# A change to a kernel

A Trainium2 kernel in raw Bass. Each change is traced through the code before it is run; then its result is given, and at the end why.

## The inputs

From the reference program:

~~~python
D_MODEL = 1024
BATCH = 1
SEQ = 256
DEPTH = 1
D_MIX = D_MODEL
HG_WIDTH = D_MIX // 2
HG_DK = 128
HG_DV = 128
HG_HEADS = HG_WIDTH // HG_DV
HG_CHUNK = 64
NSA_WIDTH = D_MIX - HG_WIDTH
NSA_DH = 64
NSA_HEADS = NSA_WIDTH // NSA_DH
NSA_KV_HEADS = 2
NSA_GROUP = NSA_HEADS // NSA_KV_HEADS
CMP_LEN = 32
CMP_STRIDE = 16
SLC_LEN = 64
SLC_TOPK = 16
WIN = 512
Q_BLOCK = 128
PLE_DIM = 256
PEER_HEADS = 8
PEER_NKEYS = 128
PEER_N = PEER_NKEYS * PEER_NKEYS
PEER_DKEY = 256
PEER_TOPK = 16
PEER_TOKEN_BLOCK = 128
EPS = 1e-6
KV_WIDTH = NSA_KV_HEADS * NSA_DH
SPLIT_SIZES = (HG_WIDTH, HG_WIDTH, HG_WIDTH, HG_WIDTH, NSA_WIDTH,
               KV_WIDTH, KV_WIDTH, KV_WIDTH, KV_WIDTH, KV_WIDTH, KV_WIDTH, 3 * NSA_HEADS)
SPLIT_POINTS = tuple(int(v) for v in np.cumsum(SPLIT_SIZES)[:-1])
D_IN = int(sum(SPLIT_SIZES))
DEPTH_2 = 2
GRID_W = 64
CTX_LEN = 256
N_MIXERS = 4
HEAD_DIM = 64
ROPE_THETA = 10000.0
NA_HEADS = 16
NA_WIN_H = 8
NA_WIN_W = 16
GQA_HEADS = 16
SWA_HEADS = 16
def setup_inputs(seed=0):
    out = dict(first_inputs(seed))
    for name, value in second_inputs(seed + 1).items():
        if name != "x":
            out[name + "_2"] = value
    return out
def setup_inputs(seed=0):
    import zlib
    import numpy as np
    out = dict(_drawn_inputs(seed))
    spreads = {}
    factors = {'hg_lb_logits': 5.987,
     'hg_out_norm': 4.235,
     'nsa_q_norm': 3.884,
     'nsa_k_norm': 4.191,
     'cmp_pe': 2.918,
     'nsa_out_norm': 3.095,
     'ffn_norm': 2.823,
     'ple_gate_norm': 8.0,
     'ada_b_2': 3.045,
     'norm_mix_2': 8.0,
     'norm_ffn_2': 8.0,
     'norm_final_2': 2.718,
     'na_rpb_2': 8.0,
     'gqa_q_gain_2': 8.0,
     'gqa_k_gain_2': 8.0}
    for name, (base, spread) in spreads.items():
        noise = np.random.default_rng([zlib.crc32(name.encode()), seed]).standard_normal(out[name].shape)
        drawn = base * np.exp(spread * noise) if base else spread * noise
        out[name] = __import__('jax').numpy.asarray(drawn.astype(out[name].dtype))
    for name, factor in factors.items():
        out[name] = (out[name] * factor).astype(out[name].dtype)
    return out
~~~

## The kernel

This version passes the check below. Parts that the changes do not touch are left out, as marked.

~~~python
from contextlib import ExitStack
import numpy as np
import concourse.bass as bass
from concourse import mybir
F32 = mybir.dt.float32
F32R = mybir.dt.float32r
I32 = mybir.dt.int32
U32 = mybir.dt.uint32
ACT = mybir.ActivationFunctionType
ALU = mybir.AluOpType
AX = mybir.AxisListType
P = 128
D = 1024
C = D // P
T = 256
TB = T // P
TC = 256
# ... lines 18 to 24 left out
CMP_LEN, CMP_STRIDE = 32, 16
N_CMP = (T - CMP_LEN) // CMP_STRIDE + 1
# ... lines 27 to 31 left out
HEADS, DH = 16, 64
# ... lines 33 to 36 left out
N_MOD = 6
LAYERS = 2
# ... lines 39 to 46 stand in the diff
NSA_ORDER = [h for c in range(NSA_G) for h in (c, NSA_G + c)]
GQA_ORDER = [h for k in (0, 2) for c in range(4) for h in (4 * k + c, 4 * k + 4 + c)]
# ... lines 49 to 85 left out
    half = DH // 2
    inv = (1.0 / (np.float32(ROPE_THETA) ** (np.arange(0, half, 2, dtype=np.float32) / np.float32(half)))).astype(np.float32)
# ... lines 88 to 90 left out
    t["cos"] = np.tile(np.cos(ang), (2, 1))
    t["sin"] = np.tile(np.sin(ang), (2, 1))
# ... lines 93 to 97 left out
    def __init__(self, handle):
        self.h, self.base = handle, 0
    def at(self, n):
        return self.base + n
    def advance(self, n):
        self.base += n
def build(nc, dr):
    ctx = ExitStack()
    with ctx:
        def sem(name):
            return ctx.enter_context(nc.semaphore(name))
        def signal(name):
            return Signal(sem(name))
# ... lines 111 to 119 left out
        eps = ctx.enter_context(nc.sbuf_tensor("eps", [P, 1], F32))
        mod = ctx.enter_context(nc.sbuf_tensor("mod", [P, LAYERS, N_MOD * C, 2], F32))
        gs1 = ctx.enter_context(nc.sbuf_tensor("gs1", [P, LAYERS, C, 2], F32))
        gs2 = ctx.enter_context(nc.sbuf_tensor("gs2", [P, LAYERS, C, 2], F32))
        tokens = ctx.enter_context(ExitStack())
        hT = tokens.enter_context(nc.sbuf_tensor("hT", [P, C, T], F32, side="right"))
        ps = ctx.enter_context(nc.psum_tensor("ps", [P, 8, 512], F32))
        def v(name, i=0, n=1):
            return vec[:, VEC_AT[name] + i:VEC_AT[name] + i + n]
        def k(name, a=0, b=None):
            w = dict(CONSTS)[name]
            return kon[:, CONST_AT[name] + a:CONST_AT[name] + (w if b is None else b)]
# ... lines 132 to 136 left out
        dve_evacuated = signal("dve_evacuated")
        squares_done = signal("squares_done")
        sums_done = signal("sums_done")
        root_done = signal("root_done")
        rstd_done = signal("rstd_done")
        scaled_done = signal("scaled_done")
        rounded_done = signal("rounded_done")
        parted_done = signal("parted_done")
        dve_squares = signal("dve_squares")
        pairs_done = signal("pairs_done")
        ada_out = signal("ada_out")
        out_stored = sem("out_stored")
        pieces = []
        count = {True: 0, False: 0}
# ... lines 151 to 161 left out
        def add_lot():
            lot = len(at_ada)
            at_ada.append(add_pieces("ada_t", False, 4 * ADA[lot - 1] if lot else 0, 4 * ADA[lot]))
        top_pe = sem("top_pe_step")
# ... lines 166 to 171 stand in the diff
        at_wout = add_pieces("w_out_t")
# ... lines 173 to 178 left out
        at_plew = add_pieces("ple_gate_t")
        at_qkv = [None] * LAYERS
        at_o = [None] * LAYERS
# ... lines 182 to 220 left out
        class Parted:
            def __init__(self, src, parts, chunks):
                self.src, self.parts, self.chunks = src, parts, chunks
            def buffers(self, own):
                pass
            def act(self, act, before):
                for c in range(self.chunks):
                    before(c)
                    act.activation(self.parts[0][:, c, :], self.src[:, c, :], ACT.Copy).then_inc(rounded_done.h, 1)
            def pe(self, pe):
                pass
            def dve(self, dve, before):
                for c in range(self.chunks):
                    before(c)
                    dve.wait_ge(rounded_done.h, rounded_done.at(c + 1))
                    dve.tensor_tensor(self.parts[1][:, c, :], self.src[:, c, :], self.parts[0][:, c, :].bitcast(F32),
                                      ALU.subtract).then_inc(parted_done.h, 1)
            def end(self):
# ... lines 239 to 263 stand in the diff
                    act.activation(self.rstd[:, :], self.root[:, :], ACT.Exp, scale=-0.5).then_inc(rstd_done.h, 1)
                if self.parts:
                    for c in range(C):
                        before(c)
                        act.wait_ge(scaled_done.h, scaled_done.at(c + 1))
                        for s in range(self.segs):
                            t = self.segment(s)
                            kind, add = (ACT.Copy, {}) if self.shift is None else (ACT.Identity, {"bias": self.shift(c, s)})
# ... lines 272 to 287 stand in the diff
                        dve.wait_ge(squares_done.h, squares_done.at(c))
                        dve.wait_ge(dve_squares.h, dve_squares.at(c))
# ... lines 290 to 294 left out
                for c in range(C + 1):
# ... lines 296 to 301 left out
                    if self.parts and c >= 1:
                        before(c - 1)
                        dve.wait_ge(rounded_done.h, rounded_done.at(c))
                        for s in range(self.segs):
# ... lines 306 to 309 left out
                            else:
                                ins = dve.scalar_tensor_tensor(out=low, in0=x[:, c - 1, t], scalar=self.shift(c - 1, s), in1=high,
# ... lines 312 to 320 stand in the diff
        def products(pe, place, stationary, moving, start, stop):
            (wh, wl), (xh, xl) = stationary, moving
# ... lines 323 to 329 stand in the diff
                for j in jobs:
# ... lines 331 to 343 left out
            with ExitStack() as own, nc.Block() as block:
# ... lines 345 to 347 left out
                def _(sp):
                    if sync:
                        sync(sp)
                    loads(sp, at + RAW)
                @block.tensor
                def _(pe):
# ... lines 354 to 357 left out
                    for t, (n_pc, per, width, jobs) in enumerate(tiles):
# ... lines 359 to 367 left out
                        for g in range(g0, g0 + n_pc):
# ... lines 369 to 371 left out
                            for i in range(per):
# ... lines 373 to 376 left out
                                for j, (kind, a, b, _, _) in enumerate(jobs):
                                    if kind == "wide":
                                        w, y = [v_[:, i, a:a + P] for v_ in wp], [v_[:, c, b] for v_ in x]
                                    else:
# ... lines 381 to 386 stand in the diff
                        g0, _ = spans[t]
                        act.wait_ge(piece_used, pieces[g0 + tiles[t][0] - 1][3] + 1)
# ... lines 389 to 394 stand in the diff
                        before.act(act, lambda c: [split_hi(act, g) for g in of_first(c)])
# ... lines 396 to 405 left out
                def _(dve):
# ... lines 407 to 416 left out
                    for t, (n_pc, _, _, _) in enumerate(tiles):
                        for i in range(n_pc):
                            if spans[t][0] + i >= split_upto[0] and not (before and t == 0):
                                split_lo(dve, spans[t][0] + i)
                            if t >= 1 and i == min(1, n_pc - 1):
# ... lines 422 to 433 stand in the diff
            return [(4, 2, 512, [("wide", j * P, slice(x0, x0 + w), *out(4 * t + j)) for j in range(4)]) for t in range(n // 4)]
        def copied(n, dst, scale=None):
            if n % 2 == 0:
                return (lambda act, place: act.activation(dst, place, ACT.Copy, scale=1.0 if scale is None else scale)), None
            if scale is None:
                return None, lambda dve, place: dve.tensor_copy(dst, place)
            return None, lambda dve, place: dve.tensor_scalar(dst, place, scale, None, ALU.mult)
        def head_norm_stage(x, n, gain, lot=None, logs=False):
# ... lines 442 to 448 left out
                def _(sp):
                    if lot is not None:
                        loads(sp, lot_end(lot) + RAW)
# ... lines 452 to 463 left out
                def _(pe):
                    pe.wait_ge(squares_done.h, squares_done.at(1))
                    for g in range(groups):
                        mm = pe.matmul(ps[:, g, :], k("ones64"), sq[:, g * 512:g * 512 + 512], start=True, stop=True)
                    mm.then_inc(sums_done.h, 1)
                    if lot is not None:
                        ada_lot_pe(pe, lot, 4)
                @block.vector
                def _(dve):
                    if not logs:
                        dve.wait_ge(root_done.h, root_done.at(1))
                        dve.reciprocal(flat_rstd, sq[:, :]).then_inc(rstd_done.h, 1)
                    dve.wait_ge(rstd_done.h, rstd_done.at(1))
                    for c in range(n):
                        dve.scalar_tensor_tensor(out=x[:, c, :], in0=x[:, c, :], scalar=gain(c), in1=rstd[:, c, :],
                                                 op0=ALU.mult, op1=ALU.mult)
# ... lines 480 to 488 left out
        def lot_end(lot):
            a, b = lot_tiles(lot)
            return at_ada[lot] + 4 * (b - a)
# ... lines 492 to 524 left out
        def ada_lot_pe(pe, lot, bank0):
            for t in range(*lot_tiles(lot)):
                ada_tile_pe(pe, t, lot, bank0)
        def ada_lot_act(act, lot, bank0):
            for t in range(*lot_tiles(lot)):
                ada_tile_act(act, t, lot, bank0)
# ... lines 531 to 535 left out
        aH = [mixer.enter_context(nc.sbuf_tensor(n, [P, C, T], F32R)) for n in ("aT_hi", "aT_lo")]
# ... lines 537 to 541 left out
        mixT = mb("mixT", [P, C, T])
# ... lines 543 to 549 left out
            def _(sp):
                sp.dma_start(hT[:, :, :], dr["x_t"]).then_inc(start_loaded, 16)
                sp.dma_start(vec[:, :], dr["vecs"]).then_inc(start_loaded, 16)
                sp.dma_start(kon[:, :], dr["consts"]).then_inc(start_loaded, 16)
                loads(sp, RAW)
                sp.dma_start(mkon[:, :], dr["mix_consts"]).then_inc(mix_loaded, 16)
                sp.dma_start(cmp_pe[:, :, :], dr["cmp_pe_t"]).then_inc(mix_loaded, 16)
                sp.dma_start(cmp_w2[:, :, :], dr["cmp_w2_t"]).then_inc(mix_loaded, 16)
            @block.vector
            def _(dve):
                dve.memset(eps[:, :], EPS)
                dve.wait_ge(start_loaded, 48)
# ... lines 562 to 569 left out
        with ExitStack() as own, nc.Block() as block:
            def ob(name, shape):
                return own.enter_context(nc.sbuf_tensor(name, shape, F32))
# ... lines 573 to 588 left out
            def _(act):
# ... lines 590 to 608 left out
                for b in range(TB):
                    act.wait_ge(hg_pe, 8 + b)
                    act.activation(osq[:, b, :], ps[:, b, :], ACT.Square).then_inc(hg_act, 1)
# ... lines 612 to 617 stand in the diff
                dve.tensor_scalar(v("gqa_q"), v("gqa_q"), DH ** -0.5, None, ALU.mult)
# ... lines 619 to 662 left out
                for b in range(TB):
                    for h in range(4):
                        o = slice(h * P, h * P + P)
                        dve.scalar_tensor_tensor(out=on[:, h, b * P:b * P + P], in0=ps[:, b, o], scalar=v("hg_out", h), in1=rstd[:, b, o],
                                                 op0=ALU.mult, op1=ALU.mult).then_inc(hg_dve, 1)
                dve.wait_ge(hg_dve, 37)
# ... lines 669 to 675 stand in the diff
                ada_lot_pe(pe, HG_LOT, 4)
# ... lines 677 to 696 left out
                for b in range(TB):
# ... lines 698 to 707 left out
                    mm.then_inc(hg_pe, 1)
                pe.wait_ge(hg_act, 13)
# ... lines 710 to 716 stand in the diff
        gates = mb("gates", [P, TB, 3 * NSA_HEADS])
        cmp_act, cmp_dve, cmp_pe_step = sem("cmp_act_step"), sem("cmp_dve_step"), sem("cmp_pe_step")
        with ExitStack() as own, nc.Block() as block:
            win = own.enter_context(nc.sbuf_tensor("win", [P, 2, CMP_LEN, N_CMP], F32))
# ... lines 721 to 726 left out
            def _(sp):
                loads(sp, lot_end(CMP_LOT) + RAW)
# ... lines 729 to 783 left out
        scores_done, biased, max_done = signal("scores_done"), signal("biased"), signal("max_done")
        exp_done, probs_done, turned = signal("exp_done"), signal("probs_done"), signal("turned")
        turned_out, attended, attended_out = signal("turned_out"), signal("attended"), signal("attended_out")
        probs_link, output_hi = signal("probs_link"), signal("output_hi")
        with ExitStack() as own, nc.Block() as block:
            def ob(name, shape):
                return own.enter_context(nc.sbuf_tensor(name, shape, F32))
# ... lines 791 to 901 left out
        for s, n in ((scores_done, 1), (biased, 2), (max_done, 1), (exp_done, 3), (probs_link, 4), (probs_done, 1),
                     (turned, 1), (turned_out, 1), (attended, 1), (attended_out, 1)):
            s.advance(n * N)
# ... lines 905 to 916 stand in the diff
            def ob(name, shape, dt=F32):
# ... lines 918 to 924 stand in the diff
# ... lines 925 to 936 left out
                def _(sp):
                    loads(sp, at_experts + RAW)
# ... lines 939 to 1215 left out
        split_upto[0] = after_experts + len(ahead(after_experts))
# ... lines 1217 to 1223 stand in the diff
            ada_row.append(own.enter_context(nc.sbuf_tensor("ada_row2", [2, 2, 512], F32, side="right")))
# ... lines 1225 to 1227 left out
            p_loaded, ple_step = sem("p_loaded"), sem("ple_step")
# ... lines 1229 to 1234 stand in the diff
                    Parted.act(self, act, before)
            product_stage(at_plep, pH, [(1, 2, 512, [("wide", j * P, slice(0, T), *copied(j, emb[:, 4 * t + j, :])) for j in range(4)])
                                        for t in range(2)], before=Embedded(pT_in, pH, 2), lot=PLE_LOT, sync=load_streams)
            def gated(n):
                def add(dve, place):
                    dve.tensor_tensor(sg[:, n, :], sg[:, n, :], emb[:, n, :], ALU.mult).then_inc(ple_step, 1)
# ... lines 1241 to 1269 stand in the diff
                        if i < N:
# ... lines 1271 to 1274 left out
                        if 0 <= i - 3 < N:
                            u = i - 3
# ... lines 1277 to 1283 stand in the diff
                            u = i - 5
                            _, _, _, values, half, _ = units[u]
# ... lines 1286 to 1294 stand in the diff
                    if bias_loaded:
                        dve.wait_ge(bias_loaded, 16)
                    for i in range(N + 6):
# ... lines 1298 to 1306 left out
                        if 0 <= i - 2 < N:
                            u, at = i - 2, (i - 2) % DEEP
# ... lines 1309 to 1315 stand in the diff
                            dve.wait_ge(output_hi.h, output_hi.at(u + 1))
                            dve.tensor_tensor(place[1], ps[64 * half:64 * half + 64, 4 + u % 2, 0:P], place[0].bitcast(F32), ALU.subtract).then_inc(attended_out.h, 1)
                @block.scalar
                def _(act):
                    for i in range(N + 6):
# ... lines 1321 to 1325 left out
                        if i < N:
# ... lines 1327 to 1344 stand in the diff
                    o = h2[:, n, s * T:s * T + T]
# ... lines 1346 to 1355 stand in the diff
                def activated(t, j):
# ... lines 1357 to 1368 left out
                with nc.Block() as block:
# ... lines 1370 to 1372 left out
                    def _(sp):
                        loads(sp, g0 + FC + RAW)
                    @block.tensor
                    def _(pe):
                        for f in range(FC):
                            n_ = pieces[g0 + f][3]
                            pe.wait_ge(lo_done, n_ + 1)
                            for n in range(C):
# ... lines 1381 to 1400 stand in the diff
            qT, kT, vt = ob("na_q", [P, C, TT]), ob("na_k", [P, C, TT]), ob("na_v", [P, TT // P, D])
            bias = ob("na_bias", [P, HEADS, TB, T])
            oT = x2H
            bias_loaded = sem("bias_loaded")
# ... lines 1405 to 1411 stand in the diff
                half, c = h % 2, h // 2
                r = slice(64 * half, 64 * half + 64)
                for qb in range(TB):
                    q0 = qb * P
                    units.append((qT[r, c, q0:q0 + P], kT[r, c, :], bias[:, h, qb, :], [vt[:, j, h * DH:h * DH + DH] for j in range(4)],
                                  half, [y[r, c, q0:q0 + P] for y in oT]))
# ... lines 1418 to 1458 stand in the diff
                for half in range(2):
                    r, kv = slice(64 * half, 64 * half + 64), 2 * (c // 4) + half
                    for qb in range(TB):
# ... lines 1462 to 1488 stand in the diff
    return a.reshape(-1, P).T
# ... lines 1490 to 1497 left out
    consts, mix_consts, rope = const_tables()
# ... lines 1499 to 1502 left out
    nsa, gqa = _heads(NSA_ORDER), _heads(GQA_ORDER)
# ... lines 1504 to 1554 left out
            "ada_b": _column(f["ada_b_2"].reshape(-1)), "gqa_q": np.tile(f["gqa_q_gain_2"][0], 2)[:, None],
            "gqa_k": np.tile(f["gqa_k_gain_2"][0], 2)[:, None],
# ... lines 1557 to 1563 left out
    arrays, dr = {}, {}
# ... lines 1565 to 1568 left out
        dr[name] = [given(f"{name}_{i}", x) for i, x in enumerate(a)] if isinstance(a, list) else given(name, a)
    dr["out_t"] = nc.dram_tensor("out_t", (P, C, T), F32, kind="ExternalOutput").ap()
# ... lines 1571 to 1573 left out
~~~

## The check

Each version is built for the chip and then run in the instruction-level simulator with its race detector on. The run must end, and the outputs must be finite and agree with the reference within bounds. A version can fail by a data race, a semaphore race, a deadlock, NaN or inf, wrong values, a read of memory that it has not written, or a refusal by the build. The simulator fills memory that was never written with NaN and refuses most reads of bytes that still belong to an earlier tile.

## Change 1, to the kernel above

~~~diff
--- before.py
+++ after.py
@@ -39,8 +39,8 @@
 ROPE_THETA = 10000.0
 TT = T + TC
 ADA_TILES = LAYERS * N_MOD * D // 512
-ADA = (3, 5, 7, 8, 22, ADA_TILES)
-HG_LOT, QK_LOT, CMP_LOT, OUT_LOT, TOP_LOT, PLE_LOT = range(len(ADA))
+ADA = (3, 5, 7, 9, 10, 22, ADA_TILES)
+HG_LOT, HG_END_LOT, QK_LOT, CMP_LOT, OUT_LOT, TOP_LOT, PLE_LOT = range(len(ADA))
 PIECE = 1024
 RAW = 4
 SPLIT = 3
@@ -166,6 +166,7 @@
         at_in = add_pieces("w_in_t")
         add_lot()
         add_lot()
+        add_lot()
         at_cmp = add_pieces("cmp_w1_t", split=False)
         add_lot()
         add_lot()
@@ -239,25 +240,40 @@
                 rounded_done.advance(self.chunks)
                 parted_done.advance(self.chunks)
         class Norm:
-            def __init__(self, src, n, gain, shift=None, segs=1, parts=None, dst=None, first=None, logs=False):
+            def __init__(self, src, n, gain, shift=None, segs=1, parts=None, dst=None, logs=False, early=False):
                 self.src, self.n, self.gain, self.shift, self.segs = src, n, gain, shift, segs
-                self.parts, self.x, self.first, self.logs = parts, dst, first, logs
+                self.parts, self.x, self.logs, self.early = parts, dst, logs, early
             def buffers(self, own):
                 def ob(name, shape):
                     return own.enter_context(nc.sbuf_tensor(numbered(name), shape, F32))
                 self.rstd = ob("rstd", [P, self.n])
                 self.root = self.rstd if self.logs else ob("root", [P, self.n])
+                self.idle = ob("table_load", [P, 1])
                 if self.x is None:
                     self.x = ob("normed", [P, C, self.n])
             def segment(self, s):
                 w = self.n // self.segs
                 return slice(s * w, s * w + w)
+            def squares(self, act, a, b):
+                for c in range(a, b):
+                    act.wait_ge(dve_evacuated.h, dve_evacuated.at(c + 1))
+                    act.activation(self.x[:, c, :], self.src[:, c, :], ACT.Square).then_inc(squares_done.h, 1)
+            def sums(self, pe):
+                for c in range(C):
+                    pe.wait_ge(squares_done.h, squares_done.at(c + 1))
+                    mm = pe.matmul(ps[:, 0, 0:self.n], k("ones"), self.x[:, c, :], start=(c == 0), stop=(c == C - 1))
+                mm.then_inc(sums_done.h, 1)
+            def end_early(self):
+                squares_done.advance(C)
+                sums_done.advance(1)
             def act(self, act, before):
                 x, half = self.x, C // 2
-                for c in range(half):
-                    act.activation(x[:, c, :], self.src[:, c, :], ACT.Square).then_inc(squares_done.h, 1)
-                act.wait_ge(sums_done.h, sums_done.at(1))
-                act.activation(self.root[:, :], ps[:, 7, 0:self.n], ACT.Ln if self.logs else ACT.Sqrt,
+                if not self.early:
+                    for c in range(half):
+                        act.activation(x[:, c, :], self.src[:, c, :], ACT.Square).then_inc(squares_done.h, 1)
+                    act.activation(self.idle[:, :], eps[:, :], ACT.Ln if self.logs else ACT.Sqrt)
+                    act.wait_ge(sums_done.h, sums_done.at(1))
+                act.activation(self.root[:, :], ps[:, 0, 0:self.n], ACT.Ln if self.logs else ACT.Sqrt,
                                bias=eps[:, :], scale=1.0 / D).then_inc(root_done.h, 1)
                 if self.logs:
                     act.wait_ge(root_done.h, root_done.at(1))
@@ -272,16 +288,16 @@
                             ins = act.activation(self.parts[0][:, c, t], x[:, c, t], kind, **add)
                         ins.then_inc(rounded_done.h, 1)
             def pe(self, pe):
+                if self.early:
+                    return
                 half = C // 2
                 for c in range(half):
                     pe.wait_ge(pairs_done.h, pairs_done.at(c + 1))
-                    mm = pe.matmul(ps[:, 7, 0:self.n], k("ones"), self.x[:, half + c, :], start=(c == 0), stop=(c == half - 1))
+                    mm = pe.matmul(ps[:, 0, 0:self.n], k("ones"), self.x[:, half + c, :], start=(c == 0), stop=(c == half - 1))
                 mm.then_inc(sums_done.h, 1)
             def dve(self, dve, before):
                 x, half = self.x, C // 2
-                if self.first:
-                    self.first(dve)
-                for c in range(half + 1):
+                for c in range(0 if self.early else half + 1):
                     if c < half:
                         dve.tensor_tensor(x[:, half + c, :], self.src[:, half + c, :], self.src[:, half + c, :], ALU.mult).then_inc(dve_squares.h, 1)
                     if c >= 1:
@@ -312,9 +328,11 @@
                                                                op0=ALU.add, op1=ALU.subtract)
                         ins.then_inc(parted_done.h, 1)
             def end(self):
-                for s, n in ((squares_done, C // 2), (dve_squares, C // 2), (pairs_done, C // 2), (sums_done, 1), (root_done, 1),
-                             (rstd_done, 1), (scaled_done, C)):
+                for s, n in ((root_done, 1), (rstd_done, 1), (scaled_done, C)):
                     s.advance(n)
+                if not self.early:
+                    for s, n in ((squares_done, C // 2), (dve_squares, C // 2), (pairs_done, C // 2), (sums_done, 1)):
+                        s.advance(n)
                 if self.parts:
                     rounded_done.advance(C)
                     parted_done.advance(C)
@@ -323,7 +341,7 @@
             pe.matmul(place, wh, xh, start=start, stop=False)
             pe.matmul(place, wh, xl, start=False, stop=False)
             return pe.matmul(place, wl, xh, start=False, stop=stop)
-        def product_stage(first, x, tiles, before=None, lot=None, sync=None):
+        def product_stage(first, x, tiles, before=None, lot=None, sync=None, then=None, last=None):
             at, a_n, d_n, spans = first, 0, 0, []
             for n_pc, per, width, jobs in tiles:
                 outs = []
@@ -381,6 +399,8 @@
                                         w, y = [v_[:, c, b:b + P] for v_ in x], [v_[:, i, a] for v_ in wp]
                                     mm = products(pe, place(t, j), w, y, first_c, last_c)
                             mm.then_inc(piece_used, 1)
+                    if then:
+                        then.sums(pe)
                 @block.scalar
                 def _(act):
                     def take_out(t):
@@ -389,6 +409,8 @@
                         for j, job in enumerate(tiles[t][3]):
                             if job[3] is not None:
                                 job[3](act, place(t, j)).then_inc(act_evacuated.h, 1)
+                        if then:
+                            then.squares(act, 4 * t, 4 * t + 4)
                     if lot is not None:
                         ada_lot_act(act, lot, 4)
                     if before:
@@ -422,12 +444,16 @@
                                 take_out(t - 1)
                     for g in after:
                         split_lo(dve, g)
+                    if last:
+                        last(dve)
                     take_out(len(tiles) - 1)
             split_upto[0] = at + len(after)
             act_evacuated.advance(a_n)
             dve_evacuated.advance(d_n)
             if before:
                 before.end()
+            if then:
+                then.end_early()
             if lot is not None:
                 ada_out.advance(1)
         def wide_tiles(n, w, out, x0=0):
@@ -612,6 +638,7 @@
                 act.wait_ge(hg_pe, 10)
                 act.activation(osq[:, :, :].rearrange("p b n -> p (b n)"), ps[:, 2:4, :].rearrange("p b n -> p (b n)"),
                                ACT.Sqrt, bias=eps[:, :], scale=1.0 / P).then_inc(hg_act, 1)
+                ada_lot_act(act, HG_END_LOT, 4)
             @block.vector
             def _(dve):
                 dve.tensor_scalar(v("nsa_q"), v("nsa_q"), NSA_DH ** -0.5, None, ALU.mult)
@@ -669,7 +696,7 @@
                 dve.tensor_tensor(mixT[:, 0:4, :].rearrange("p h t -> p (h t)"), fl(on), fl(gate), ALU.mult)
             @block.sync
             def _(sp):
-                loads(sp, lot_end(HG_LOT) + RAW)
+                loads(sp, lot_end(HG_END_LOT) + RAW)
             @block.tensor
             def _(pe):
                 pe.wait_ge(hg_cond, 1)
@@ -710,7 +737,8 @@
                 for b in range(TB):
                     mm = pe.matmul(ps[:, 2 + b, :], k("ones"), osq[:, b, :], start=True, stop=True)
                 mm.then_inc(hg_pe, 1)
-        ada_out.advance(1)
+                ada_lot_pe(pe, HG_END_LOT, 4)
+        ada_out.advance(2)
         head_norm_stage(nqk, 6, lambda c: v("nsa_q") if c < 4 else v("nsa_k", c - 3), lot=QK_LOT)
         kcn = mb("kcn", [P, N_CMP])
         vcs = mb("vcs", [N_CMP, P])
@@ -905,12 +933,14 @@
         head_norm_stage(mixT[:, 4:8, :], 4, lambda c: v("nsa_out", c), lot=OUT_LOT)
         def add_to_tokens(n):
             return None, lambda dve, place: dve.tensor_tensor(hT[:, n, :], hT[:, n, :], place, ALU.add)
-        product_stage(at_wout, aH, wide_tiles(C, T, add_to_tokens), before=Parted(mixT, aH, C))
+        x_space = ctx.enter_context(ExitStack())
+        ffn_norm = Norm(hT, T, lambda c, s: v("ffn_norm", c), dst=x_space.enter_context(nc.sbuf_tensor("x_ffn", [P, C, T], F32, side="right")), early=True)
+        product_stage(at_wout, aH, wide_tiles(C, T, add_to_tokens), before=Parted(mixT, aH, C), then=ffn_norm)
         mixer.close()
         peer = ctx.enter_context(ExitStack())
         def pb(name, shape, dt=F32):
             return peer.enter_context(nc.sbuf_tensor(name, shape, dt))
-        xH = [pb(n, [P, C, T], F32R) for n in ("xT_hi", "xT_lo")]
+        ffn_norm.parts = xH = [pb(n, [P, C, T], F32R) for n in ("xT_hi", "xT_lo")]
         keyT, wT = pb("keyT", [P, 2, T]), pb("wT", [P, T])
         top_act, top_dve, sel_step = sem("top_act_step"), sem("top_dve_step"), sem("sel_step")
         with ExitStack() as own:
@@ -918,7 +948,8 @@
                 return own.enter_context(nc.sbuf_tensor(name, shape, dt))
             qT = ob("qT", [P, PK_SETS, T])
             product_stage(at_wq, xH, wide_tiles(PK_SETS, T, lambda j: copied(j, qT[:, j, :])),
-                          before=Norm(hT, T, lambda c, s: v("ffn_norm", c), parts=xH))
+                          before=ffn_norm)
+            x_space.close()
             ks = ob("key_scores", [P, TB, PK_SETS, PK_KEYS])
             top_s = ob("top_s", [P, TB, PK_HEADS, 2, PK_TOP])
             top_i = ob("top_i", [P, TB, PK_HEADS, 2, PK_TOP], U32)
@@ -1217,7 +1248,22 @@
         peer.close()
         h2 = ctx.enter_context(nc.sbuf_tensor("h2", [P, C, TT], F32))
         x2H = [ctx.enter_context(nc.sbuf_tensor(n, [P, C, TT], F32R)) for n in ("x2_hi", "x2_lo")]
+        x2 = ctx.enter_context(nc.sbuf_tensor("x2", [P, C, TT], F32))
         ctx_loaded, mod_step = sem("ctx_loaded"), sem("mod_step")
+        def mix_norm(i):
+            return Norm(h2, TT, lambda c, s: gs1[:, i, c, s:s + 1], lambda c, s: mod[:, i, c, s:s + 1], segs=2, parts=x2H, dst=x2,
+                        logs=True, early=True)
+        def ffn_norm_of(i, w):
+            return Norm(h2[:, :, 0:w], w, lambda c, s: gs2[:, i, c, s:s + 1], lambda c, s: mod[:, i, 3 * C + c, s:s + 1],
+                        segs=w // T, parts=[y[:, :, 0:w] for y in x2H], dst=x2[:, :, 0:w], logs=True, early=True)
+        def finish_modulations(dve):
+            every = mod[:, :, :, :].rearrange("p l j s -> p (l j) s")
+            dve.tensor_tensor(every, every, v("ada_b", 0, LAYERS * N_MOD * C).unsqueeze(2).broadcast_to([P, LAYERS * N_MOD * C, 2]), ALU.add).then_inc(mod_step, 1)
+            dve.wait_ge(mod_step, 1)
+            for i in range(LAYERS):
+                for g, name, at in ((gs1, "mix2", C), (gs2, "ffn2", 4 * C)):
+                    dve.scalar_tensor_tensor(out=g[:, i, :, :], in0=mod[:, i, at:at + C, :], scalar=1.0,
+                                             in1=v(name, i * C, C).unsqueeze(2).broadcast_to([P, C, 2]), op0=ALU.add, op1=ALU.mult)
         with ExitStack() as own:
             def ob(name, shape, dt=F32):
                 return own.enter_context(nc.sbuf_tensor(name, shape, dt))
@@ -1229,6 +1275,7 @@
             def load_streams(sp):
                 sp.dma_start(pT_in[:, :, :], dr["p_t"]).then_inc(p_loaded, 16)
                 sp.dma_start(h2[:, :, T:TT], dr["ctx_t"]).then_inc(ctx_loaded, 16)
+                sp.wait_ge(ctx_loaded, 16)
             class Embedded(Parted):
                 def act(self, act, before):
                     act.wait_ge(p_loaded, 16)
@@ -1241,29 +1288,24 @@
                     dve.wait_ge(ple_step, n + 1)
                     return dve.tensor_tensor(h2[:, n, 0:T], hT[:, n, :], sg[:, n, :], ALU.add)
                 return (lambda act, place: act.activation(sg[:, n, :], place, ACT.Sigmoid)), add
-            product_stage(at_plew, xgH, wide_tiles(C, T, gated), before=Norm(hT, T, lambda c, s: v("ple_norm", c), parts=xgH, logs=True))
+            mix0_norm = mix_norm(0)
+            product_stage(at_plew, xgH, wide_tiles(C, T, gated), before=Norm(hT, T, lambda c, s: v("ple_norm", c), parts=xgH, logs=True),
+                          then=mix0_norm, last=finish_modulations)
         tokens.close()
-        def finish_modulations(dve):
-            dve.wait_ge(ctx_loaded, 16)
-            every = mod[:, :, :, :].rearrange("p l j s -> p (l j) s")
-            dve.tensor_tensor(every, every, v("ada_b", 0, LAYERS * N_MOD * C).unsqueeze(2).broadcast_to([P, LAYERS * N_MOD * C, 2]), ALU.add).then_inc(mod_step, 1)
-            dve.wait_ge(mod_step, 1)
-            for i in range(LAYERS):
-                for g, name, at in ((gs1, "mix2", C), (gs2, "ffn2", 4 * C)):
-                    dve.scalar_tensor_tensor(out=g[:, i, :, :], in0=mod[:, i, at:at + C, :], scalar=1.0,
-                                             in1=v(name, i * C, C).unsqueeze(2).broadcast_to([P, C, 2]), op0=ALU.add, op1=ALU.mult).then_inc(mod_step, 1)
-            dve.wait_ge(mod_step, 1 + 2 * LAYERS)
-        def attention(units, nk, name, bias_loaded=None):
-            N, KB = len(units), nk // P
+        def attention(units, name, bias_loaded=None):
+            N, N_BIAS = len(units), sum(u[2] is not None for u in units)
+            WIDE = max(u[1].shape[-1] for u in units)
             DEEP, BANKS = 5, (0, 1, 6, 7)
             with ExitStack() as own, nc.Block() as block:
-                pr = own.enter_context(nc.sbuf_tensor(name + "_pr", [P, DEEP, nk], F32))
+                pr = own.enter_context(nc.sbuf_tensor(name + "_pr", [P, DEEP, WIDE], F32))
                 nm = own.enter_context(nc.sbuf_tensor(name + "_nm", [P, DEEP], F32))
                 sums = own.enter_context(nc.sbuf_tensor(name + "_sums", [P, DEEP], F32))
                 inv = own.enter_context(nc.sbuf_tensor(name + "_inv", [P, DEEP], F32))
-                pT = own.enter_context(nc.sbuf_tensor(name + "_pT", [P, 2, nk], F32))
+                pT = own.enter_context(nc.sbuf_tensor(name + "_pT", [P, 2, WIDE], F32))
+                def nk(u):
+                    return units[u][1].shape[-1]
                 def scores(i):
-                    return ps[:, BANKS[i % len(BANKS)], 0:nk]
+                    return ps[:, BANKS[i % len(BANKS)], 0:nk(i)]
                 @block.tensor
                 def _(pe):
                     for i in range(N + 5):
@@ -1277,7 +1319,7 @@
                             pe.wait_ge(probs_done.h, probs_done.at(u + 1))
                             if u >= 2:
                                 pe.wait_ge(turned_out.h, turned_out.at(u - 1))
-                            for j in range(KB):
+                            for j in range(nk(u) // P):
                                 mm = pe.transpose(ps[:, 2 + u % 2, j * P:j * P + P], pr[:, u % DEEP, j * P:j * P + P], k("ident"))
                             mm.then_inc(turned.h, 1)
                         if 0 <= i - 5 < N:
@@ -1286,9 +1328,9 @@
                             pe.wait_ge(turned_out.h, turned_out.at(u + 1))
                             if u >= 2:
                                 pe.wait_ge(attended_out.h, attended_out.at(u - 1))
-                            for j in range(KB):
+                            for j in range(nk(u) // P):
                                 mm = pe.matmul(ps[64 * half:64 * half + 64, 4 + u % 2, 0:P], values[j], pT[:, u % 2, j * P:j * P + P],
-                                               start=(j == 0), stop=(j == KB - 1))
+                                               start=(j == 0), stop=(j == nk(u) // P - 1))
                             mm.then_inc(attended.h, 1)
                 @block.vector
                 def _(dve):
@@ -1309,7 +1351,7 @@
                             dve.wait_ge(exp_done.h, exp_done.at(u + 1))
                             dve.reciprocal(inv[:, at:at + 1], sums[:, at:at + 1]).then_inc(probs_link.h, 1)
                             dve.wait_ge(probs_link.h, probs_link.at(u + 1))
-                            dve.tensor_scalar(pr[:, at, :], pr[:, at, :], inv[:, at:at + 1], None, ALU.mult).then_inc(probs_done.h, 1)
+                            dve.tensor_scalar(pr[:, at, 0:nk(u)], pr[:, at, 0:nk(u)], inv[:, at:at + 1], None, ALU.mult).then_inc(probs_done.h, 1)
                         if 0 <= i - 6 < N:
                             u = i - 6
                             _, _, _, _, half, place = units[u]
@@ -1327,18 +1369,17 @@
                             act.wait_ge(max_done.h, max_done.at(i + 1))
                             if i >= DEEP:
                                 act.wait_ge(turned.h, turned.at(i - DEEP + 1))
-                            act.activation(pr[:, i % DEEP, :], scores(i), ACT.Exp, bias=nm[:, i % DEEP:i % DEEP + 1],
+                            act.activation(pr[:, i % DEEP, 0:nk(i)], scores(i), ACT.Exp, bias=nm[:, i % DEEP:i % DEEP + 1],
                                            accum_out=sums[:, i % DEEP:i % DEEP + 1]).then_inc(exp_done.h, 1)
                         if 0 <= i - 4 < N:
                             u = i - 4
                             act.wait_ge(turned.h, turned.at(u + 1))
                             if u >= 2:
                                 act.wait_ge(attended.h, attended.at(u - 1))
-                            act.activation(pT[:, u % 2, :], ps[:, 2 + u % 2, 0:nk], ACT.Copy).then_inc(turned_out.h, 1)
+                            act.activation(pT[:, u % 2, 0:nk(u)], ps[:, 2 + u % 2, 0:nk(u)], ACT.Copy).then_inc(turned_out.h, 1)
             for s in (scores_done, max_done, exp_done, probs_link, probs_done, turned, turned_out, attended, output_hi, attended_out):
                 s.advance(N)
-            if units[0][2] is not None:
-                biased.advance(N)
+            biased.advance(N_BIAS)
         def add_gated(i, n, at, w):
             def go(dve, place):
                 for s in range(w // T):
@@ -1346,10 +1387,8 @@
                     ins = dve.scalar_tensor_tensor(out=o, in0=place[:, s * T:s * T + T], scalar=mod[:, i, at + n, s:s + 1], in1=o, op0=ALU.mult, op1=ALU.add)
                 return ins
             return None, go
-        def feed_forward(i, w):
+        def feed_forward(i, w, norm, then):
             parts = [y[:, :, 0:w] for y in x2H]
-            norm = Norm(h2[:, :, 0:w], w, lambda c, s: gs2[:, i, c, s:s + 1], lambda c, s: mod[:, i, 3 * C + c, s:s + 1],
-                        segs=w // T, parts=parts, logs=True)
             with ExitStack() as own:
                 hid = [own.enter_context(nc.sbuf_tensor(f"ffn_{n}{i}", [P, FC, w], F32R)) for n in ("hi", "lo")]
                 tmp = own.enter_context(nc.sbuf_tensor(f"ffn_tmp{i}", [P, 4, w], F32))
@@ -1381,20 +1420,22 @@
                                 mm = products(pe, ps[:, n, 0:w], [y[:, n_ % SPLIT, n * P:n * P + P] for y in (whi, wlo)],
                                               [y[:, f, :] for y in hid], f == 0, f == FC - 1)
                             mm.then_inc(piece_used, 1)
+                        then.sums(pe)
                     @block.scalar
                     def _(act):
                         for g in range(max(g0, split_upto[0]), g0 + FC + len(after)):
                             split_hi(act, g)
+                        then.squares(act, 0, C)
                     @block.vector
                     def _(dve):
                         for g in range(max(g0, split_upto[0]), g0 + FC + len(after)):
                             split_lo(dve, g)
                         dve.wait_ge(piece_used, pieces[g0 + FC - 1][3] + 1)
                         for n in range(C):
-                            add_gated(i, n, 5 * C, w)[1](dve, ps[:, n, 0:w])
+                            add_gated(i, n, 5 * C, w)[1](dve, ps[:, n, 0:w]).then_inc(dve_evacuated.h, 1)
+                dve_evacuated.advance(C)
+                then.end_early()
                 split_upto[0] = g0 + FC + len(after)
-        def mix_norm(i, first=None):
-            return Norm(h2, TT, lambda c, s: gs1[:, i, c, s:s + 1], lambda c, s: mod[:, i, c, s:s + 1], segs=2, parts=x2H, first=first, logs=True)
         with ExitStack() as own:
             def ob(name, shape):
                 return own.enter_context(nc.sbuf_tensor(name, shape, F32))
@@ -1405,7 +1446,7 @@
             product_stage(at_qkv[0], x2H,
                           wide_tiles(C, TT, lambda n: copied(n, qT[:, n, :], DH ** -0.5)) + wide_tiles(C, TT, lambda n: copied(n, kT[:, n, :]))
                           + [(4, 2, 512, [("tall", slice(0, 512), b * P, *copied(b, vt[:, b, n * 512:n * 512 + 512])) for b in range(TT // P)])
-                             for n in range(2)], before=mix_norm(0, finish_modulations),
+                             for n in range(2)], before=mix0_norm,
                           sync=lambda sp: sp.dma_start(bias[:, :, :, :], dr["na_bias_t"]).then_inc(bias_loaded, 16))
             units, ctx_units = [], []
             for h in range(HEADS):
@@ -1418,41 +1459,78 @@
                     q0 += T
                     ctx_units.append((qT[r, c, q0:q0 + P], kT[r, c, T:TT], None, [vt[:, j, h * DH:h * DH + DH] for j in (2, 3)],
                                       half, [y[r, c, q0:q0 + P] for y in oT]))
-            attention(units, TT, "na", bias_loaded)
-            attention(ctx_units, TC, "nactx")
-            product_stage(at_o[0], oT, wide_tiles(C, TT, lambda n: add_gated(0, n, 2 * C, TT)))
-        feed_forward(0, TT)
+            attention(units + ctx_units, "na", bias_loaded)
+            ffn0_norm = ffn_norm_of(0, TT)
+            product_stage(at_o[0], oT, wide_tiles(C, TT, lambda n: add_gated(0, n, 2 * C, TT)), then=ffn0_norm)
+        mix1_norm = mix_norm(1)
+        feed_forward(0, TT, ffn0_norm, mix1_norm)
         with ExitStack() as own:
             def ob(name, shape):
                 return own.enter_context(nc.sbuf_tensor(name, shape, F32))
             qT, kT, vt = ob("gqa_q", [P, C, T]), ob("gqa_k", [P, 2, TT]), ob("gqa_v", [P, TT // P, GQA_KV * DH])
             rope = ob("rope", [P, 2, T])
-            rot = ob("rot", [P, C + 2, T])
-            rope_loaded, swap_done, rope_step, rope_pool = sem("rope_loaded"), sem("swap_done"), sem("rope_step"), sem("rope_pool")
+            rope_loaded, swap_done, rope_step = sem("rope_loaded"), sem("swap_done"), sem("rope_step")
             product_stage(at_qkv[1], x2H, wide_tiles(C, T, lambda n: copied(n, qT[:, n, :])) + [
                 (2, 4, 256, [("wide", n * P, slice(0, TT), *copied(n, kT[:, n, :])) for n in range(2)]),
-                (2, 4, 256, [("tall", slice(0, 256), b * P, *copied(b, vt[:, b, :])) for b in range(TT // P)])], before=mix_norm(1),
+                (2, 4, 256, [("tall", slice(0, 256), b * P, *copied(b, vt[:, b, :])) for b in range(TT // P)])], before=mix1_norm,
                           sync=lambda sp: sp.dma_start(rope[:, :, :].rearrange("p a t -> p (a t)"), dr["rope_consts"]).then_inc(rope_loaded, 16))
-            head_norm_stage(qT, C, lambda c: v("gqa_q"), logs=True)
-            head_norm_stage(kT[:, :, :].rearrange("p c (s t) -> p (c s) t", t=T), 4, lambda c: v("gqa_k"), logs=True)
-            with nc.Block() as block:
-                parts = [qT[:, c, :] for c in range(C)] + [kT[:, c, 0:T] for c in range(2)]
+            groups = [(kT[:, c, :], kT[:, c:c + 1, 0:T], "gqa_k") for c in range(2)]
+            groups += [(qT[:, c:c + 2, :].rearrange("p c t -> p (c t)"), qT[:, c:c + 2, :], "gqa_q") for c in range(0, C, 2)]
+            NG = len(groups)
+            with ExitStack() as inner, nc.Block() as block:
+                def ib(name, n):
+                    return inner.enter_context(nc.sbuf_tensor(name, [P, n, 512], F32))
+                sq, logs, rstd, rot = ib("gqa_squares", 3), ib("gqa_logs", 2), ib("gqa_rstd", 2), ib("rot", 2)
+                gq_square, gq_sum, gq_log, gq_rstd, gq_normed = (sem(n) for n in ("gq_square", "gq_sum", "gq_log", "gq_rstd", "gq_normed"))
+                def tokens_of(n):
+                    return groups[n][1].shape[1] * T
+                @block.scalar
+                def _(act):
+                    for i in range(NG + 1):
+                        if i < NG:
+                            if i >= 3:
+                                act.wait_ge(gq_sum, i - 2)
+                            act.activation(sq[:, i % 3, :], groups[i][0], ACT.Square).then_inc(gq_square, 1)
+                        if i >= 1:
+                            n = i - 1
+                            act.wait_ge(gq_sum, n + 1)
+                            act.activation(logs[:, n % 2, :], ps[:, n % 2, :], ACT.Ln, bias=eps[:, :], scale=1.0 / DH).then_inc(gq_log, 1)
+                            if n >= 2:
+                                act.wait_ge(gq_normed, n - 1)
+                            act.wait_ge(gq_log, n + 1)
+                            act.activation(rstd[:, n % 2, :], logs[:, n % 2, :], ACT.Exp, scale=-0.5).then_inc(gq_rstd, 1)
                 @block.tensor
                 def _(pe):
-                    for n, x in enumerate(parts):
-                        if n >= 8:
-                            pe.wait_ge(rope_step, 2 * (n - 8) + 1)
-                        pe.matmul(ps[:, n % 8, 0:T], k("swap"), x, start=True, stop=True).then_inc(swap_done, 1)
+                    for i in range(NG + 2):
+                        if i < NG:
+                            pe.wait_ge(gq_square, i + 1)
+                            if i >= 2:
+                                pe.wait_ge(gq_log, i - 1)
+                            pe.matmul(ps[:, i % 2, :], k("ones64"), sq[:, i % 3, :], start=True, stop=True).then_inc(gq_sum, 1)
+                        if i >= 2:
+                            n = i - 2
+                            pe.wait_ge(gq_normed, n + 1)
+                            if n >= 2:
+                                pe.wait_ge(rope_step, 2 * (n - 2) + 1)
+                            pe.matmul(ps[:, 2 + n % 2, 0:tokens_of(n)], k("swap"), groups[n][1], start=True, stop=True).then_inc(swap_done, 1)
                 @block.vector
                 def _(dve):
                     dve.wait_ge(rope_loaded, 16)
-                    for n, x in enumerate(parts):
-                        dve.wait_ge(swap_done, n + 1)
-                        dve.tensor_tensor(rot[:, n, :], ps[:, n % 8, 0:T], rope[:, 1, :], ALU.mult).then_inc(rope_step, 1)
-                        dve.tensor_tensor(x, x, rope[:, 0, :], ALU.mult).then_inc(rope_step, 1)
-                    for n, x in enumerate(parts):
-                        dve.wait_ge(rope_step, 2 * n + 2)
-                        dve.tensor_tensor(x, x, rot[:, n, :], ALU.add)
+                    for i in range(NG + 1):
+                        if i < NG:
+                            x, _, gain = groups[i]
+                            dve.wait_ge(gq_rstd, i + 1)
+                            dve.scalar_tensor_tensor(out=x, in0=x, scalar=v(gain), in1=rstd[:, i % 2, :], op0=ALU.mult, op1=ALU.mult).then_inc(gq_normed, 1)
+                        if i >= 1:
+                            n = i - 1
+                            x, w = groups[n][1], groups[n][1].shape[1]
+                            cos, sin = (rope[:, j:j + 1, :].broadcast_to([P, w, T]) for j in range(2))
+                            turned_ = rot[:, n % 2, 0:w * T].rearrange("p (c t) -> p c t", t=T)
+                            dve.wait_ge(swap_done, n + 1)
+                            dve.tensor_tensor(turned_, ps[:, 2 + n % 2, 0:w * T].rearrange("p (c t) -> p c t", t=T), sin, ALU.mult).then_inc(rope_step, 1)
+                            dve.tensor_tensor(x, x, cos, ALU.mult).then_inc(rope_step, 1)
+                            dve.wait_ge(rope_step, 2 * n + 2)
+                            dve.tensor_tensor(x, x, turned_, ALU.add)
             units = []
             oT = x2H
             for c in range(C):
@@ -1462,27 +1540,26 @@
                         q0 = qb * P
                         units.append((qT[r, c, q0:q0 + P], kT[r, c // 4, :], None, [vt[:, j, kv * DH:kv * DH + DH] for j in range(4)],
                                       half, [y[r, c, q0:q0 + P] for y in oT]))
-            attention(units, TT, "gqa")
-            product_stage(at_o[1], oT, wide_tiles(C, T, lambda n: add_gated(1, n, 2 * C, T)))
-        feed_forward(1, T)
-        result = ctx.enter_context(nc.sbuf_tensor("result", [P, C, T], F32))
+            attention(units, "gqa")
+            ffn1_norm = ffn_norm_of(1, T)
+            product_stage(at_o[1], oT, wide_tiles(C, T, lambda n: add_gated(1, n, 2 * C, T)), then=ffn1_norm)
+        final_norm = Norm(h2[:, :, 0:T], T, lambda c, s: v("final", c), dst=x2[:, :, 0:T], logs=True, early=True)
+        feed_forward(1, T, ffn1_norm, final_norm)
         with ExitStack() as own, nc.Block() as block:
-            norm = Norm(h2[:, :, 0:T], T, lambda c, s: v("final", c), dst=result, logs=True)
-            norm.buffers(own)
+            final_norm.buffers(own)
             @block.scalar
             def _(act):
-                norm.act(act, None)
-            @block.tensor
-            def _(pe):
-                norm.pe(pe)
+                final_norm.act(act, None)
             @block.vector
             def _(dve):
-                norm.dve(dve, None)
+                final_norm.dve(dve, None)
             @block.sync
             def _(sp):
-                sp.wait_ge(scaled_done.h, scaled_done.at(C))
-                sp.dma_start(dr["out_t"], result[:, :, :]).then_inc(out_stored, 16)
-                sp.wait_ge(out_stored, 16)
+                for part in range(2):
+                    c = slice(part * C // 2, part * C // 2 + C // 2)
+                    sp.wait_ge(scaled_done.h, scaled_done.at(c.stop))
+                    sp.dma_start(dr["out_t"][:, c, :], x2[:, c, 0:T]).then_inc(out_stored, 16)
+                sp.wait_ge(out_stored, 32)
 def _feature_major(a):
     return np.ascontiguousarray(a.T.reshape(-1, P, a.shape[0]).transpose(1, 0, 2))
 def _column(a):
~~~

### Trace

1. Hunks in order.
   - ADA gains a seventh lot, HG_END_LOT, and there is one more `add_lot()`.
   - Norm loses `first`, gains `early`, `squares`, `sums`, `end_early` and the `table_load` buffer, and its sum moves from bank 7 to bank 0.
   - product_stage gains `then` and `last`.
   - The HG block runs a second lot, and `ada_out.advance(2)` replaces 1.
   - `x_ffn` [P,C,T] sits on the right side and is freed by `x_space.close()`. `x2` [P,C,TT] is permanent.
   - finish_modulations moves into the PLE gate stage, and SP waits on ctx_loaded in load_streams.
   - attention takes units of mixed width.
   - feed_forward takes `norm` and `then`.
   - The GQA head norms and rope become one pipeline with five new semaphores.
   - The final norm works in `x2` and stores in two DMAs.

2. Lots. ADA_TILES = 2*6*1024/512 = 24. The lots are 0-3, 3-5, 5-7, 7-9, 9-10, 10-22 and 22-24. The printed calls are now three before at_cmp and two after; before they were two and two. The two further lots were added in unseen lines and still are, so seven match seven. HG loads to `lot_end(HG_END_LOT) + RAW`, which covers the second lot. On PE and ACT the second lot follows the last printed HG instruction, in banks from 4, while the final HG sums use banks 2 and 3. The bodies of ada_tile_pe and ada_tile_act are left out, so how `ada_out` is counted across two lots in one block is not visible. The advance of 2 matches one increment per lot.

3. Early norm and the missing wait. Does Norm.act read bank 0 without `sums_done`? When early, it skips that wait. The sum is made by `then.sums(pe)` in the previous block, and its reader is in a later Block. The kernel already hands data over this way: the last DVE product into mixT has no increment and is read in the next block. The block boundary orders it.

4. Counts of the early path. `squares` waits for `dve_evacuated.at(c + 1)`. In the w_out, gate and attention output stages every one of 8 jobs has a DVE part, so c=0 waits 1 and c=7 waits 8. Each call precedes `dve_evacuated.advance(d_n)` in Python order. `sums` waits squares 1 to 8, and end_early advances 8 and 1. `end` skips those same signals when early. For add_gated the increment sits on the last segment's instruction, and VectorE is strict FIFO.

5. Bank 0 reuse. Could the sum overwrite job 0's product? Its first matmul needs square 0, hence DVE evacuation 0. In the gate stage the sigmoid reads the place on ACT before square 0 on the same queue. In feed_forward bank n holds output n, and `dve_evacuated` for n=0 follows the read of bank 0. While PE writes bank 0, DVE reads banks 1 to 7, which are different banks. The `place` function is left out; its 512-wide jobs fill a whole bank.

6. Cross-wait in take_out. ACT now waits for DVE inside take_out(0). DVE calls take_out(0) after splitting pieces 0 and 1 of tile 1, which need ACT's split_hi for them. If ACT called take_out before those, both would stop. The ACT loop is left out (lines 396-405), so the order is not settled; a position mirroring `i == min(1, n_pc - 1)` is safe. At the tail DVE splits `after` first, and ACT's part is unseen too. This remains the main risk.

7. First reads. mix0_norm squares all 512 columns of h2. Columns 256:512 come from the ctx DMA, waited by SP in the earlier Embedded stage through `sp.wait_ge(ctx_loaded, 16)`. Columns 0:256 are written by the gate DVE add that increments `dve_evacuated`. Both are ordered. `eps` is set in the start block before the table_load reads it.

8. finish_modulations. It runs as `last` on DVE. The final lot, PLE_LOT, ended one stage earlier. The add increments mod_step and DVE waits 1 before reading mod. gs1 and gs2 are read in later blocks. The removed ctx_loaded wait is covered by step 7.

9. x2 lifetimes. ffn0_norm's squares are summed in the attention output stage, and its scaled values are used up in feed_forward's first stage; mix1_norm's squares come in its second block. x2H (oT) is read by the attention output stage, then rewritten one block later. The final store reads x2 columns 0:256 after scaled_done 4 and 8; out_stored reaches 32.

10. x2 replaces a 16 KiB `normed` where `before` is a TT-wide Norm, so those product stages barely grow. NA attention holds h2 16, x2H 32, x2 16, q/k/v 48 and bias 32 = 144 KiB, plus pr 10 and pT 4 = 158 KiB. Raw and split pieces, if 4 KiB each, would add 16 + 24 = 40, giving 198 against about 208 KiB. Constants are a few KiB. The exact total cannot be formed. x_ffn is 8 KiB on top of the right side and is released before later users; the mixer total is unseen.

11. Attention. The 32 biased units come first, then 32 ctx units of width 256 with two values, and nk//P = 2. pr, pT, transpose and reads all use nk(u), so no stale columns enter. Slot waits depend on the index alone. `biased.advance(32)` matches biased increments, as the biased units are indices 0 to 31.

12. GQA pipeline, NG=6.
    - ACT square i=3 waits gq_sum 1, which frees slot 0.
    - PE sum i=2 waits gq_log 1, so bank 0 has been read.
    - ACT rstd n=2 waits gq_normed 1.
    - PE swap n=2 waits rope_step 1, so bank 2 has been read.
    - DVE at i=3 needs gq_rstd 4, hence sum 3. Before that PE does swap 0, needing gq_normed 1, available from DVE i=0.
    - DVE i=3 then waits swap_done 3, which PE issues at i=4 after square 4 and log 2. ACT reaches both without DVE 3's later work.
    - Last: ACT n=5, PE i=7 swap 5, DVE i=6 waits swap_done 6. No cycle.

13. GQA values and operands. k is normalised over 512 columns and roped over 0:256, as before. cos is rope row 0, sin row 1. DVE's cos multiply follows swap_done, so the swap has read x, and the add waits 2n+2. tensor_tensor takes one PSUM input. The swap matmul takes a [P,2,256] moving operand into 512 columns, an equal count within one bank; a stricter shape check by the builder is not shown.

14. Weighing. No printed line yields a fault. The riskiest new access is the unguarded bank 0 read in early Norm.act, closed by the block boundary after `then.sums(pe)`. The open points are the ACT order in product_stage, ada_out across two lots, and space. The forecast is a pass, with a deadlock as the next candidate.

Verdict before the run: it passes the check (chance of passing: 77 in 100).

### Result

The version failed with a data race.

~~~text
RaceCondition: Single-core race (core 0)
WRITE(x2) without proper synchronization with prior op READ(x2) which is PE instruction #8471, but this WRITE is only synchronized with PE instructions through #8466.
Prior Instruction I-8758 :  PE Matmult wait:S[squares_done]>=19 out=[dt.float32@ps_set:[[4096, 128], [1, 512]]] in=[dt.float32@x2_set+2048:[[4096, 128], [1, 512]], dt.float32@kon_set+128:[[640, 128], [1, 128]]] start_tensor_calc=False stop_tensor_calc=False tile_size=(128, 128) tile_position=(0, 0) 
Current Instruction I-8835 : ACT Activation wait:S[dve_evacuated]>=37 out=[dt.float32@x2_set+2048:[[4096, 128], [1, 512]]] in=[dt.float32@h2_set+2048:[[4096, 128], [1, 512]], 0, 1, 0] func=ActivationFunctionType.Square  update:S[squares_done]++1
~~~

## Trying a fix

I-8758 is chunk 4 of `sums` (x2+2048, squares_done>=19); I-8835 is chunk 4 of `squares` (dve_evacuated>=37). As 19 is `at(5)`, the base is 14. In the gate stage, `before` is the non-early `ple_norm` Norm, whose ACT part adds C // 2 = 4 squares before `then`'s, but `before.end()` advances the base only after both are emitted. Those four raise the semaphore to 18, and `squares(act, 0, 4)` to 22, so the waits 19 to 22 pass before squares 4 to 7 exist. The write is ordered only through PE #8466, likely the last product; #8471 is five later. The added `then.sums(pe)` set it off. The sum must wait past those four. An offset there leaves `before`'s counts alone; the other `then` stages have `Parted` or no `before`, and `feed_forward` needs none.

~~~diff
--- before.py
+++ after.py
@@ -259,7 +259,7 @@
                     act.wait_ge(dve_evacuated.h, dve_evacuated.at(c + 1))
                     act.activation(self.x[:, c, :], self.src[:, c, :], ACT.Square).then_inc(squares_done.h, 1)
-            def sums(self, pe):
+            def sums(self, pe, earlier=0):
                 for c in range(C):
-                    pe.wait_ge(squares_done.h, squares_done.at(c + 1))
+                    pe.wait_ge(squares_done.h, squares_done.at(earlier + c + 1))
                     mm = pe.matmul(ps[:, 0, 0:self.n], k("ones"), self.x[:, c, :], start=(c == 0), stop=(c == C - 1))
                 mm.then_inc(sums_done.h, 1)
@@ -401,5 +401,5 @@
                             mm.then_inc(piece_used, 1)
                     if then:
-                        then.sums(pe)
+                        then.sums(pe, C // 2 if isinstance(before, Norm) and not before.early else 0)
                 @block.scalar
                 def _(act):
~~~

In the gate stage the waits become 19 to 26, so each sum chunk follows its own square; after the block `end` adds 4 and `end_early` adds 8, and the base 26 equals the count reached. No other stage changes its count, and no buffer grows. The sum now depends on the last evacuations, which wait for products already issued, so no cycle is added. The later attention, GQA pipeline and final norm may still hide a fault, since the first run stopped in the gate stage. Chance of passing: 82 in 100.

The patched version passed the check.

The pass confirms the counts: in the gate stage the sum now waits for its own squares, with a final base of 26. The two hunks were tested together, and the patched version was not run on a chip. The patch cures the fault and gives up no part of the change and no overlap that was sound. The offset is zero at the other `then` stages, and the printed lines show no other place to mend.

## Why change 1 failed

A wait for at least a count does not tell whose increments made it up. With a base that moves only after the block, a later user of the semaphore in that block must therefore add the increments that earlier users make there. Before the change the gate stage had one: the PLE norm's squares, on which its DVE part waits, while `Norm.pe` waits on `pairs_done`.

On a chip the waits for chunks 4 to 7 can also be met before those chunks are written, so the sum can include unwritten bytes (not run).

The trace in hindsight. Step 4 failed. It says "`sums` waits squares 1 to 8, and end_early advances 8 and 1", assuming that only `then.squares` increments `squares_done` in the block. It listed the gate stage but never put `before` and `then` side by side. The printed call passes both, and each Square in the non-early branch of `Norm.act` carries `.then_inc(squares_done.h, 1)`.

Step 5 inherits the error: "Its first matmul needs square 0" does not follow from the wait on `squares_done` in the gate stage, so that wait gives bank 0 no protection there. Step 14 then named the wrong access as riskiest, and its "No printed line yields a fault" is false: the printed wait in `sums` and the printed gate call yield this one.

Step 12 holds. It numbers sums, squares and logs from 0 and semaphores by their values: DVE at i=3 needs `gq_rstd` 4, hence sum 3, which is `gq_sum` 4. PE at i=4 waits `gq_square` 5 and `gq_log` 3, which are square 4 and log 2. The patched version keeps that pipeline.

To carry over. When a change adds a second user of a counted semaphore to one block, list every increment of it in that block and check each wait against a base that moves only after the block.
